# A change to a kernel

A Trainium2 kernel in Tile for eight cores. Each change is traced through the code before it is run; then its result is given, and at the end why.

## The inputs

From the reference program:

~~~python
D_MODEL = 2048
BATCH = 1
SEQ = 256
DEPTH = 2
BLOCK_Q = 128
RMS_EPS = 1e-6
ROPE_THETA = 10000.0
MASK_VALUE = -1e30
DA_HEADS = 8
DA_QK_DIM = 128
DA_V_DIM = 2 * DA_QK_DIM
DA_WIDTH = DA_HEADS * DA_V_DIM
LAMBDA_STD = 0.1
SB_HEADS = 16
SB_HEAD_DIM = 128
SB_WIDTH = SB_HEADS * SB_HEAD_DIM
SEGMENT_SIZES = (
    2 * DA_HEADS * DA_QK_DIM,
    2 * DA_HEADS * DA_QK_DIM,
    DA_WIDTH,
    DA_WIDTH,
    SB_WIDTH,
    SB_WIDTH,
    SB_WIDTH,
    SB_WIDTH,
    D_MODEL,
    D_MODEL,
)
IN_COLS = sum(SEGMENT_SIZES)
kernel_name = "hybrid_diffattn_stickbreaking_gated"
_drawn_inputs = setup_float32
def setup_float32(seed: int = 0) -> dict:
    key = jax.random.key(0)
    ks = jax.random.split(key, 13)
    f32 = jnp.float32
    x = jax.random.normal(ks[0], (BATCH, SEQ, D_MODEL), f32)
    norm_gain = 1.0 + 0.02 * jax.random.normal(ks[1], (DEPTH, D_MODEL), f32)
    w_in = jax.random.normal(ks[2], (DEPTH, D_MODEL, IN_COLS), f32) * D_MODEL ** -0.5
    qk_q_gain = 1.0 + 0.02 * jax.random.normal(ks[3], (DEPTH, DA_QK_DIM), f32)
    qk_k_gain = 1.0 + 0.02 * jax.random.normal(ks[4], (DEPTH, DA_QK_DIM), f32)
    lambda_q1 = LAMBDA_STD * jax.random.normal(ks[5], (DEPTH, DA_QK_DIM), f32)
    lambda_k1 = LAMBDA_STD * jax.random.normal(ks[6], (DEPTH, DA_QK_DIM), f32)
    lambda_q2 = LAMBDA_STD * jax.random.normal(ks[7], (DEPTH, DA_QK_DIM), f32)
    lambda_k2 = LAMBDA_STD * jax.random.normal(ks[8], (DEPTH, DA_QK_DIM), f32)
    subln_gain = 1.0 + 0.02 * jax.random.normal(ks[9], (DEPTH, DA_V_DIM), f32)
    w_branch_a = jax.random.normal(ks[10], (DEPTH, DA_WIDTH, D_MODEL), f32) * DA_WIDTH ** -0.5
    w_branch_b = jax.random.normal(ks[11], (DEPTH, SB_WIDTH, D_MODEL), f32) * SB_WIDTH ** -0.5
    w_out = jax.random.normal(ks[12], (DEPTH, D_MODEL, D_MODEL), f32) * D_MODEL ** -0.5
    return {"x": x, "norm_gain": norm_gain, "w_in": w_in,
            "qk_q_gain": qk_q_gain, "qk_k_gain": qk_k_gain,
            "lambda_q1": lambda_q1, "lambda_k1": lambda_k1,
            "lambda_q2": lambda_q2, "lambda_k2": lambda_k2,
            "subln_gain": subln_gain, "w_branch_a": w_branch_a,
            "w_branch_b": w_branch_b, "w_out": w_out}
def setup_float32(seed=0):
    import zlib
    import numpy as np
    out = dict(_drawn_inputs(seed))
    spreads = {}
    factors = {'norm_gain': 3.514,
     'qk_q_gain': 8.0,
     'qk_k_gain': 8.0,
     'lambda_k2': 7.793,
     'subln_gain': 8.0}
    for name, (base, spread) in spreads.items():
        noise = np.random.default_rng([zlib.crc32(name.encode()), seed]).standard_normal(out[name].shape)
        drawn = base * np.exp(spread * noise) if base else spread * noise
        out[name] = __import__('jax').numpy.asarray(drawn.astype(out[name].dtype))
    for name, factor in factors.items():
        out[name] = (out[name] * factor).astype(out[name].dtype)
    return out
def setup_inputs():
    return {k: jnp.asarray(v).astype(jnp.bfloat16) for k, v in setup_float32(0).items()}
~~~

## The kernel

This version passes the check below.

~~~python
import math
import ml_dtypes
import numpy as np
import concourse.bass as bass
from concourse import mybir
F32 = mybir.dt.float32
F32R = mybir.dt.float32r
F16 = mybir.dt.float16
BF = mybir.dt.bfloat16
I32 = mybir.dt.int32
AF = mybir.ActivationFunctionType
OP = mybir.AluOpType
AX = mybir.AxisListType
PE, ACT, DVE, POOL, SP = (
    mybir.EngineType.PE,
    mybir.EngineType.Activation,
    mybir.EngineType.DVE,
    mybir.EngineType.Pool,
    mybir.EngineType.SP,
)
EPS = 1e-6
NEG = -1e30
SCALE = 128**-0.5
def input_shard_spec():
    c = ("core_a", "core_b", "hbm")
    return {
        "w_branch_a": (None, None, c),
        "w_branch_b": (None, None, c),
        "w_out": (None, None, c),
    }
def _tables():
    d = 128
    inv = np.exp(-(np.arange(0, d, 2, dtype=np.float32) / d) * np.float32(math.log(10000.0))).astype(np.float32)
    ang = np.arange(256, dtype=np.float32)[:, None] * inv[None, :]
    cos, sin = np.cos(ang).astype(np.float32), np.sin(ang).astype(np.float32)
    t = np.stack([np.concatenate([cos, cos], 1), np.concatenate([-sin, sin], 1)], 1)
    return np.ascontiguousarray(t.reshape(2, 128, 2, 128).transpose(1, 0, 2, 3)).astype(np.float32)
def _consts():
    i = np.arange(128)
    ident = np.eye(128, dtype=np.float32)
    causal = np.where(i[None, :] <= i[:, None], 0.0, NEG).astype(np.float32)
    strict_t = np.where(i[:, None] < i[None, :], 0.0, NEG).astype(np.float32)
    tri = np.where(i[:, None] >= i[None, :], -1.0, 0.0).astype(np.float32)
    ones = -np.ones((128, 128), np.float32)
    f32 = np.ascontiguousarray(np.stack([ident, tri, ones], 1))
    bf = np.ascontiguousarray(np.stack([ident, causal, strict_t], 1)).astype(ml_dtypes.bfloat16)
    return f32, bf
def kernel(tc, ins, outs):
    nc = tc.nc
    pid = nc.sync.partition_id()
    cos_sin = nc.inline_tensor(_tables(), name="rope_tables")
    f32c, bfc = _consts()
    const_np = nc.inline_tensor(f32c, name="const_mats")
    const_bf = nc.inline_tensor(bfc, name="const_bf")
    nc.scalar.preload_act_table_set("natural_log_exp_and_others")
    from contextlib import ExitStack
    with ExitStack() as st:
        one = st.enter_context(tc.tile_pool(name="one", bufs=1))
        wp = st.enter_context(tc.tile_pool(name="wp", bufs=16))
        tp2 = st.enter_context(tc.tile_pool(name="tp2", bufs=6))
        w32p = st.enter_context(tc.tile_pool(name="w32p", bufs=4))
        wk = st.enter_context(tc.tile_pool(name="wk", bufs=1))
        wk2 = st.enter_context(tc.tile_pool(name="wk2", bufs=2))
        sm = st.enter_context(tc.tile_pool(name="sm", bufs=4))
        ps = st.enter_context(tc.tile_pool(name="ps", bufs=1, space=bass.MemoryType.PSUM))
        def ptile(tag, shape=(128, 512), dt=F32, bufs=2):
            return ps.tile(list(shape), dt, tag=tag, name=tag, bufs=bufs)
        hg16 = [one.tile([128, 8, 256], F16, name=f"hg16_{b}") for b in range(2)]
        hg32 = [one.tile([128, 8, 257], F32R, name=f"hg32_{b}") for b in range(2)]
        gua = [one.tile([128, 8, 256], F16, name=f"gua{b}") for b in range(2)]
        gub = [one.tile([128, 8, 256], F16, name=f"gub{b}") for b in range(2)]
        gy = [one.tile([128, 8, 256], F16, name=f"gy{b}") for b in range(2)]
        gx = [t[:].bitcast(BF) for t in gua]
        G = [list(range(8))]
        NS = 4 * 3 + 4 + 2 + 2
        shared = [t[:] for grp in (hg16, hg32, gua, gub, gy) for t in grp]
        cc = st.enter_context(tc.collective(replica_groups=G, shared_outs=shared, sems=NS))
        st.enter_context(tc.manual_schedule(engines={PE, SP, POOL}))
        sems = list(cc.sems)
        def bcast(dst, src):
            s = sems.pop(0)
            inc = cc.remote_dma_broadcast_einops(dst, src, remote_sem=s, repeat="R p f -> S p R f")
            cc.wait_inc(s, inc, acquire=[dst])
        xt = [wp.tile([128, 2048], BF, tag="w", name=f"xt{b}") for b in range(2)]
        cm = one.tile([128, 3, 128], F32, name="cm")
        bmat = one.tile([128, 3, 128], BF, name="bmat")
        grow = one.tile([32, 128], BF, name="grow")
        grow2 = one.tile([14, 128], BF, name="grow2")
        cs = one.tile([128, 2, 2, 128], F32, name="cs")
        xo_in = one.tile([128, 2, 256], BF, name="xo_in")
        gains = one.tile([128, 2, 256], BF, name="gains")
        nc.scalar.dma_start(grow[:], ins["norm_gain"].rearrange("l (k p) -> (l k) p", p=128))
        nc.scalar.dma_start(cm[:, 0, :], const_np[:, 0, :])
        for b in range(2):
            for hf in range(2):
                nc.sync.dma_start(
                    xt[b][:, hf * 1024 : (hf + 1) * 1024],
                    ins["x"][0, b * 128 : (b + 1) * 128, hf * 1024 : (hf + 1) * 1024],
                )
        def load_late():
            for i, name in enumerate(("qk_q_gain", "qk_k_gain")):
                nc.sync.dma_start(
                    gains[:, i, :], ins[name].rearrange("l c -> (l c)").unsqueeze(0).to_broadcast([128, 256])
                )
            nc.sync.dma_start(cs[:], cos_sin[:, :, :, :])
            nc.sync.dma_start(cm[:, 1:3, :], const_np[:, 1:3, :])
            nc.sync.dma_start(bmat[:], const_bf[:, :, :])
            nc.sync.dma_start(
                grow2[0:2, :], ins["norm_gain"][1, bass.ds(pid * 256, 256)].rearrange("(j p) -> j p", p=128)
            )
            nc.sync.dma_start(grow2[2:6, :], ins["subln_gain"].rearrange("l (j p) -> (l j) p", p=128))
            for i, name in enumerate(("lambda_q1", "lambda_q2", "lambda_k1", "lambda_k2")):
                nc.sync.dma_start(grow2[6 + 2 * i : 8 + 2 * i, :], ins[name][:, :])
            nc.sync.dma_start(
                xo_in[:], ins["x"][0][:, bass.ds(pid * 256, 256)].rearrange("(b p) n -> p b n", p=128)
            )
        def seg_load(l, a, b2, nm):
            tiles = []
            for i in range(4):
                t = wp.tile([128, 4, 512], BF, tag="w", name=f"w{nm}{l}_{i}")
                for j, s in enumerate((a, b2)):
                    nc.sync.dma_start(
                        t[:, :, j * 256 : (j + 1) * 256],
                        ins["w_in"][l][i * 512 : (i + 1) * 512, bass.ds(pid * 256 + s * 2048, 256)].rearrange(
                            "(k p) n -> p k n", p=128
                        ),
                    )
                tiles.append(t)
            return tiles
        SEG = dict(qk=(0, 1), sqk=(4, 5), v=(2, 6), z=(3, 7), g=(9, 8))
        W = [{}, {}]
        def load(l, nm):
            if nm in SEG:
                W[l][nm] = seg_load(l, *SEG[nm], nm)
                return
            W[l][nm] = []
            if nm == "ab":
                for i in range(4):
                    t = wp.tile([128, 2, 4, 256], BF, tag="w", name=f"wab{l}_{i}")
                    for j, n2 in enumerate(("w_branch_b", "w_branch_a")):
                        nc.sync.dma_start(
                            t[:, j], ins[n2][l][i * 512 : (i + 1) * 512, :].rearrange("(k p) n -> p k n", p=128)
                        )
                    W[l][nm].append(t)
            else:
                for i in range(2):
                    t = wp.tile([128, 8, 256], BF, tag="w", name=f"wo{l}_{i}")
                    for j in range(2):
                        nc.sync.dma_start(
                            t[:, j * 4 : (j + 1) * 4],
                            ins["w_out"][l][i * 1024 + j * 512 : i * 1024 + (j + 1) * 512, :].rearrange(
                                "(k p) n -> p k n", p=128
                            ),
                        )
                    W[l][nm].append(t)
        def convert(l):
            W[l]["qk32"] = []
            for i in range(4):
                t = w32p.tile([128, 4, 512], F32R, tag="w32", name=f"w32_{l}_{i}")
                for k in range(4):
                    if k % 2:
                        nc.scalar.copy(t[:, k, :], W[l]["qk"][i][:, k, :])
                    else:
                        nc.vector.tensor_copy(t[:, k, :], W[l]["qk"][i][:, k, :])
                W[l]["qk32"].append(t)
        ident = cm[:, 0, :]
        id16 = one.tile([128, 128], F16, name="id16")
        idb, mcaus, mstrict = bmat[:, 0, :], bmat[:, 1, :], bmat[:, 2, :]
        tri, nones = cm[:, 1, :], cm[:, 2, :]
        mean256 = one.tile([128, 128], F32R, name="mean256")
        gT = one.tile([128, 16], F32, name="gT")
        g2T = one.tile([128, 14], F32, name="g2T")
        gown = g2T[:, 0:2]
        growf = one.tile([32, 128], F32, name="growf")
        grow2f = one.tile([14, 128], F32, name="grow2f")
        epst = one.tile([128, 1], F32, name="epst")
        nc.vector.memset(epst[:], EPS)
        xoT = [one.tile([128, 256], F32, name=f"xoT{b}") for b in range(2)]
        NR = {}
        rstd, rp, eprp, ss = {}, {}, {}, {}
        def prep(b):
            ss[b] = sm.tile([128, 2], F32, tag="ss0", name="ss0")
            junk = tp2.tile([128, 512], BF, tag="t2k", name="junk")
            nc.scalar.activation(junk[:], xt[b][:, 0:512], AF.Square, accum_out=ss[b][:, 0:1])
            v = sm.tile([128, 1], F32, tag="v0", name="v0")
            nc.vector.tensor_scalar(v[:], ss[b][:, 0:1], 1.0 / 512, EPS, OP.mult, OP.add)
            nc.scalar.activation(v[:], v[:], AF.Ln)
            rs = sm.tile([128, 1], F32, tag="rs0", name="rs0")
            nc.scalar.activation(rs[:], v[:], AF.Exp, scale=-0.5)
            r = one.tile([128, 1], F32, name=f"rp{b}")
            nc.vector.tensor_scalar(r[:].bitcast(I32), rs[:].bitcast(I32), 0x7F800000, None, OP.bitwise_and)
            rp[b] = r
            dg = wk2.tile([128, 128], BF, tag="diag", name="diag")
            nc.vector.tensor_scalar(dg[:], ident, r[:], None, OP.mult)
            if b == 0:
                nc.vector.tensor_copy(growf[:], grow[:])
                gps = ptile("ov", bufs=1)
                nc.tensor.transpose(gps[:, 0:32], growf[:], cm[0:32, 0, 0:32])
                nc.vector.tensor_copy(gT[:], gps[:, 0:16])
            for i in range(4):
                tp = ptile("tr")
                for k in range(4):
                    kk = i * 4 + k
                    nc.tensor.matmul(
                        tp[:, k * 128 : (k + 1) * 128], xt[b][:, kk * 128 : (kk + 1) * 128], dg[:],
                        start=True, stop=True,
                    )
                nc.vector.tensor_tensor(
                    hg32[b][:, 2 * i : 2 * i + 2, 0:256].rearrange("p r (j t) -> p r j t", j=2),
                    tp[:].rearrange("p (r j t) -> p r j t", r=2, j=2),
                    gT[:, i * 4 : i * 4 + 4].rearrange("p (r j) -> p r j", r=2).unsqueeze(3)
                    .to_broadcast([128, 2, 2, 128]), OP.mult,
                )
        def prep16(b):
            for i in range(4):
                nc.scalar.copy(hg16[b][:, 2 * i : 2 * i + 2, :], hg32[b][:, 2 * i : 2 * i + 2, 0:256].bitcast(F32))
        def exact(b):
            r = rp[b]
            nc.scalar.activation(junkl[:, 0:1536], xt[b][:, 512:2048], AF.Square, accum_out=ss[b][:, 1:2])
            e = one.tile([128, 1], F32, name=f"eprp{b}")
            nc.vector.tensor_scalar(e[:], r[:], r[:], EPS, OP.mult, OP.mult)
            eprp[b] = e
            sv = sm.tile([128, 1], F32, tag="sv", name="sv")
            nc.vector.tensor_tensor(sv[:], ss[b][:, 0:1], ss[b][:, 1:2], OP.add)
            nc.vector.tensor_scalar(sv[:], sv[:], r[:], r[:], OP.mult, OP.mult)
            nc.vector.tensor_scalar(sv[:], sv[:], 1.0 / 2048, e[:], OP.mult, OP.add)
            nc.scalar.activation(sv[:], sv[:], AF.Ln)
            rd = one.tile([128, 1], F32, name=f"rstd0_{b}")
            nc.scalar.activation(rd[:], sv[:], AF.Exp, scale=-0.5)
            rstd[0, b] = rd
        def rows(l, b):
            n = 2 if l == 0 else 1
            dg = wk2.tile([128, 2, 128], F32, tag="dgr", name="dgr", bufs=1)
            for i, c in enumerate((rstd[l, b], rp[b])[:n]):
                nc.vector.tensor_scalar(dg[:, i], ident, c[:], None, OP.mult)
            tp = ptile("tr")
            nc.tensor.matmul(tp[:, 0 : n * 128], nones, dg[:, 0:n], start=True, stop=True)
            NR[l, b] = one.tile([128, n, 128], F32, name=f"NR{l}{b}")
            nc.vector.tensor_copy(NR[l, b][:], tp[:, 0 : n * 128].rearrange("p (n t) -> p n t", n=n))
        def late_consts():
            nc.vector.tensor_copy(id16[:], ident)
            nc.vector.tensor_scalar(mean256[:], nones, -1.0 / 256, None, OP.mult)
            nc.vector.tensor_copy(grow2f[:], grow2[:])
            gps = ptile("ov", bufs=1)
            nc.tensor.transpose(gps[:, 0:14], grow2f[:], cm[0:14, 0, 0:14])
            nc.vector.tensor_copy(g2T[:], gps[:, 0:14])
            lp = sm.tile([128, 4], F32, tag="lp", name="lp", bufs=1)
            nc.vector.tensor_tensor(lp[:], g2T[:, 6:10], g2T[:, 10:14], OP.mult)
            nc.tensor.matmul(gps[:, 16:20], nones, lp[:], start=True, stop=True)
            le = sm.tile([128, 4], F32, tag="le", name="le", bufs=1)
            nc.scalar.activation(le[:], gps[:, 16:20], AF.Exp, scale=-1.0)
            for l in range(2):
                li = 0.8 - 0.6 * math.exp(-0.3 * l)
                nlam[l] = one.tile([128, 1], F32, name=f"nlam{l}")
                nc.vector.tensor_tensor(nlam[l][:], le[:, 2 + l : 3 + l], le[:, l : l + 1], OP.subtract)
                nc.vector.tensor_scalar(nlam[l][:], nlam[l][:], li, None, OP.subtract)
                nsg[l] = one.tile([128, 2], F32, name=f"nsg{l}")
                nc.vector.tensor_scalar(nsg[l][:], g2T[:, 2 + 2 * l : 4 + 2 * l], li - 1.0, None, OP.mult)
        def own_x():
            for b in range(2):
                tp = ptile("tr")
                for j in range(2):
                    nc.tensor.matmul(
                        tp[:, j * 128 : (j + 1) * 128], xo_in[:, b, j * 128 : (j + 1) * 128], idb, start=True, stop=True
                    )
                nc.vector.tensor_copy(xoT[b][:], tp[:, 0:256])
        CT, ST, nsg, nlam = {}, {}, {}, {}
        def tables(l):
            gf = sm.tile([128, 2, 128], F32, tag="gf", name="gf", bufs=1)
            nc.gpsimd.tensor_scalar(gf[:, 0], gains[:, 0, l * 128 : (l + 1) * 128], SCALE, None, OP.mult)
            nc.gpsimd.tensor_copy(gf[:, 1], gains[:, 1, l * 128 : (l + 1) * 128])
            for b in range(2):
                CT[l, b] = one.tile([128, 2, 128], F32, name=f"CT{l}{b}")
                ST[l, b] = one.tile([128, 2, 128], F32, name=f"ST{l}{b}")
                for i in range(2):
                    nc.gpsimd.tensor_tensor(CT[l, b][:, i, :], cs[:, b, 0, :], gf[:, i], OP.mult)
                    nc.gpsimd.tensor_tensor(ST[l, b][:, i, 0:64], cs[:, b, 1, 0:64], gf[:, i, 64:128], OP.mult)
                    nc.gpsimd.tensor_tensor(ST[l, b][:, i, 64:128], cs[:, b, 1, 64:128], gf[:, i, 0:64], OP.mult)
        def h16(b, k):
            return hg16[b][:, k // 2, (k % 2) * 128 : (k % 2) * 128 + 128]
        def h32(b, k):
            return hg32[b][:, k // 2, (k % 2) * 128 : (k % 2) * 128 + 128]
        def chunk(t, k):
            return t[:, k // 2, (k % 2) * 128 : (k % 2) * 128 + 128]
        def projT(b, wt):
            p = ptile("pj", bufs=3)
            for k in range(16):
                for g in range(4):
                    nc.tensor.matmul(
                        p[:, g * 128 : (g + 1) * 128], wt[k // 4][:, k % 4, g * 128 : (g + 1) * 128], h16(b, k),
                        start=(k == 0 and g == 0), stop=(k == 15 and g == 3), skip_group_check=True,
                    )
            return p
        KT, SKT, V = {}, {}, {}
        for l in range(2):
            KT[l] = wk.tile([128, 2, 256], F32, tag="KT", name="KT")
            SKT[l] = wk.tile([128, 2, 256], F16, tag="SKT", name="SKT")
            V[l] = wk.tile([128, 2, 512], F16, tag="V", name="V")
        class Blk:
            def __init__(s, l, b):
                s.l, s.b, s.nk = l, b, b + 1
                s.tok = slice(b * 128, (b + 1) * 128)
            def Q(s, *others):
                blks = (s,) + others
                for t in blks:
                    t.qp = ptile("pj", bufs=3)
                for i in range(4):
                    for t in blks:
                        for k in range(4 * i, 4 * i + 4):
                            nc.tensor.matmul(
                                t.qp[:], h32(t.b, k), W[s.l]["qk32"][i][:, k % 4, :], start=(k == 0), stop=(k == 15)
                            )
            def R(s):
                l, b = s.l, s.b
                sred = sm.tile([128, 1], F32, tag="sred", name="sred")
                nc.vector.tensor_reduce(
                    sred[:], hg32[b][:, :, 256:257].bitcast(F32).rearrange("p r o -> p (r o)"), AX.X, OP.add
                )
                nc.vector.tensor_scalar(sred[:], sred[:], -1.0 / 2048, eprp[b][:], OP.mult, OP.add)
                nc.scalar.activation(sred[:], sred[:], AF.Ln)
                rd = one.tile([128, 1], F32, name=f"rstd1_{b}")
                nc.scalar.activation(rd[:], sred[:], AF.Exp, scale=-0.5)
                rstd[l, b] = rd
                rows(l, b)
            def QP(s):
                l, b, p = s.l, s.b, s.qp
                r = rstd[l, b]
                r2 = sm.tile([128, 1], F32, tag="r2", name="r2")
                nc.vector.tensor_scalar(r2[:], r[:], r[:], 1.0 / 128, OP.mult, OP.mult)
                sqj = wk.tile([128, 128], F32, tag="sqj", name="sqj")
                ss4 = sm.tile([128, 4], F32, tag="ss4", name="ss4")
                for g in range(4):
                    nc.scalar.activation(
                        sqj[:], p[:, g * 128 : (g + 1) * 128], AF.Square, accum_out=ss4[:, g : g + 1]
                    )
                nc.vector.tensor_scalar(ss4[:], ss4[:], r2[:], EPS, OP.mult, OP.add)
                nc.scalar.activation(ss4[:], ss4[:], AF.Ln)
                r4 = sm.tile([128, 4], F32, tag="r4", name="r4")
                nc.scalar.activation(r4[:], ss4[:], AF.Exp, scale=-0.5)
                nc.vector.tensor_scalar(r4[:], r4[:], r[:], None, OP.mult)
                qn = tp2.tile([128, 4, 128], F32, tag="t2k", name="qn")
                nc.vector.tensor_tensor(
                    qn[:], p[:].rearrange("p (g d) -> p g d", g=4), r4[:].unsqueeze(2).to_broadcast([128, 4, 128]),
                    OP.mult,
                )
                ta = tp2.tile([128, 4, 128], F32, tag="t2k", name="ta")
                tb = tp2.tile([128, 4, 128], F32, tag="t2k", name="tb")
                def v4(t):
                    return t[:].rearrange("p (i m) d -> p i m d", i=2)
                ct, sn = CT[l, b], ST[l, b]
                nc.vector.tensor_tensor(
                    v4(ta), v4(qn), ct[:].unsqueeze(2).to_broadcast([128, 2, 2, 128]), OP.mult
                )
                for lo, ro in ((0, 64), (64, 0)):
                    nc.vector.tensor_tensor(
                        v4(tb)[:, :, :, lo : lo + 64], v4(qn)[:, :, :, ro : ro + 64],
                        sn[:, :, lo : lo + 64].unsqueeze(2).to_broadcast([128, 2, 2, 64]), OP.mult,
                    )
                nc.vector.tensor_tensor(ta[:], ta[:], tb[:], OP.add)
                s.qr = ta
            def QT(s):
                tp = ptile("tr")
                for g in range(4):
                    nc.tensor.transpose(tp[:, g * 128 : (g + 1) * 128], s.qr[:, g], ident)
                s.qT = wk2.tile([128, 2, 128], F32, tag="qT", name="qT")
                nc.vector.tensor_copy(s.qT[:], tp[:, 0:256].rearrange("p (m t) -> p m t", m=2))
                nc.scalar.copy(KT[s.l][:, :, s.tok], tp[:, 256:512].rearrange("p (m t) -> p m t", m=2))
            def DS(s):
                l, b, N, kT = s.l, s.b, s.nk * 128, KT[s.l]
                sc = ptile("sc")
                scv = sc[:, 0 : 2 * N].rearrange("p (m k) -> p m k", m=2)
                for m in range(2):
                    nc.tensor.matmul(scv[:, m, :], s.qT[:, m, :], kT[:, m, 0:N], start=(m == 0), stop=False,
                                     skip_group_check=True)
                    nc.tensor.matmul(scv[:, m, b * 128 : N], idb, mcaus, start=False, stop=(m == 1),
                                     skip_group_check=True)
                mx = sm.tile([128, 2], F32, tag="mx", name="mx")
                nc.vector.tensor_reduce(mx[:], scv, AX.X, OP.max, negate=True)
                pr = tp2.tile([128, 2, 256], F32, tag="t2k", name="pr")
                s2 = sm.tile([128, 2], F32, tag="s2", name="s2")
                for m in range(2):
                    nc.scalar.activation(
                        pr[:, m, 0:N], scv[:, m, :], AF.Exp, bias=mx[:, m : m + 1], accum_out=s2[:, m : m + 1]
                    )
                rc = sm.tile([128, 2], F32, tag="rc", name="rc")
                nc.vector.reciprocal(rc[:], s2[:])
                nc.vector.tensor_scalar(pr[:, 1, 0:N], pr[:, 1, 0:N], rc[:, 1:2], nlam[l][:], OP.mult, OP.mult)
                s.a16 = wk2.tile([128, 256], F16, tag="a16", name="a16")
                nc.vector.scalar_tensor_tensor(
                    s.a16[:, 0:N], pr[:, 0, 0:N], rc[:, 0:1], pr[:, 1, 0:N], OP.mult, OP.add
                )
            def AT(s):
                N = s.nk * 128
                tp = ptile("tr", (128, 512), F16)
                for kt in range(s.nk):
                    nc.tensor.transpose(tp[:, kt * 128 : (kt + 1) * 128], s.a16[:, kt * 128 : (kt + 1) * 128], id16[:])
                s.aT = wk2.tile([128, 256], F16, tag="aT", name="aT")
                nc.vector.tensor_copy(s.aT[:, 0:N], tp[:, 0:N])
            def K(s):
                s.kp = projT(s.b, W[s.l]["sqk"])
            def KP(s):
                p = s.kp
                nr = NR[s.l, s.b][:, 0:1, :].to_broadcast([128, 2, 128])
                s.sqT = wk2.tile([128, 2, 128], F16, tag="sqT", name="sqT")
                nc.vector.scalar_tensor_tensor(
                    s.sqT[:], p[:, 0:256].rearrange("p (m t) -> p m t", m=2), -SCALE, nr, OP.mult, OP.mult
                )
                nc.vector.scalar_tensor_tensor(
                    SKT[s.l][:, :, s.tok], p[:, 256:512].rearrange("p (m t) -> p m t", m=2), -1.0, nr, OP.mult, OP.mult
                )
            def SS(s):
                b, nk, N, skT = s.b, s.nk, s.nk * 128, SKT[s.l]
                s.sc = sc = ptile("sc")
                scv = sc[:, 0 : 2 * N].rearrange("p (h k q) -> p h k q", h=2, k=nk)
                for h in range(2):
                    for kt in range(nk):
                        diag = kt == b
                        nc.tensor.matmul(
                            scv[:, h, kt], skT[:, h, kt * 128 : (kt + 1) * 128], s.sqT[:, h, :],
                            start=(h == 0 and kt == 0), stop=False, skip_group_check=True,
                        )
                        if diag:
                            nc.tensor.matmul(scv[:, h, kt], idb, mstrict, start=False, stop=(h == 1),
                                             skip_group_check=True)
                zc = tp2.tile([128, 512], F32, tag="t2k", name="zc")
                nc.vector.tensor_scalar(zc[:, 0 : 2 * N], sc[:, 0 : 2 * N], 40.0, None, OP.min)
                nc.scalar.activation(zc[:, 0 : 2 * N], zc[:, 0 : 2 * N], AF.Exp)
                nc.scalar.activation(zc[:, 0 : 2 * N], zc[:, 0 : 2 * N], AF.Ln, bias=1.0)
                s.spt = tp2.tile([128, 512], F32, tag="t2k", name="spt")
                nc.vector.tensor_tensor(s.spt[:, 0 : 2 * N], zc[:, 0 : 2 * N], sc[:, 0 : 2 * N], OP.max)
            def SC(s):
                nk, N, sc = s.nk, s.nk * 128, s.sc
                scv = sc[:, 0 : 2 * N].rearrange("p (h k q) -> p h k q", h=2, k=nk)
                spv = s.spt[:, 0 : 2 * N].rearrange("p (h k q) -> p h k q", h=2, k=nk)
                for h in range(2):
                    for kt in range(nk):
                        nc.tensor.matmul(scv[:, h, kt], tri, spv[:, h, kt], start=False, stop=False,
                                         skip_group_check=True)
                        if kt == 0 and nk == 2:
                            nc.tensor.matmul(scv[:, h, 0], nones, spv[:, h, 1], start=False, stop=False,
                                             skip_group_check=True)
                s.wT = wk.tile([128, 512], F16, tag="wT", name="wT")
                nc.scalar.activation(s.wT[:, 0 : 2 * N], sc[:, 0 : 2 * N], AF.Exp)
            def Vp(s):
                p = ptile("pj", bufs=3)
                for k in range(16):
                    nc.tensor.matmul(p[:], h16(s.b, k), W[s.l]["v"][k // 4][:, k % 4, :], start=(k == 0),
                                     stop=(k == 15))
                nc.scalar.activation(V[s.l][:, s.b, :], p[:], AF.Copy, scale=rstd[s.l, s.b][:])
            def OUT(s):
                nk, vv = s.nk, V[s.l]
                wv = s.wT[:, 0 : 2 * nk * 128].rearrange("p (h k q) -> p h k q", h=2, k=nk)
                s.ov = ov = ptile("ov", bufs=1)
                for h in range(2):
                    for kt in range(nk):
                        nc.tensor.matmul(
                            ov[:, 256 + h * 128 : 384 + h * 128], vv[:, kt, 256 + h * 128 : 384 + h * 128],
                            wv[:, h, kt], start=(kt == 0), stop=(kt == nk - 1),
                        )
                for j in range(2):
                    for kt in range(nk):
                        nc.tensor.matmul(
                            ov[:, j * 128 : (j + 1) * 128], vv[:, kt, j * 128 : (j + 1) * 128],
                            s.aT[:, kt * 128 : (kt + 1) * 128], start=(kt == 0), stop=(kt == nk - 1),
                        )
                s.oj = wk.tile([128, 256], F32R, tag="oj", name="oj")
                nc.scalar.activation(s.oj[:], ov[:, 0:256], AF.Square)
            def RO(s):
                tp = ptile("tr")
                for j in range(2):
                    nc.tensor.matmul(tp[:, 0:128], mean256[:], s.oj[:, j * 128 : (j + 1) * 128], start=(j == 0),
                                     stop=(j == 1))
                ro = wk.tile([128, 128], F32, tag="ro", name="ro")
                nc.scalar.activation(ro[:], tp[:, 0:128], AF.Ln, bias=epst[:])
                nc.scalar.activation(ro[:], ro[:], AF.Exp, scale=-0.5)
                s.on = wk.tile([128, 2, 128], F32, tag="on", name="on")
                nc.vector.tensor_tensor(
                    s.on[:], s.ov[:, 0:256].rearrange("p (j t) -> p j t", j=2),
                    ro[:].unsqueeze(1).to_broadcast([128, 2, 128]), OP.mult,
                )
            def sig(s, p, out):
                z = tp2.tile([128, 512], F32, tag="t2k", name="z")
                nc.vector.tensor_tensor(
                    z[:].rearrange("p (g t) -> p g t", g=4), p[:].rearrange("p (g t) -> p g t", g=4),
                    NR[s.l, s.b][:, 0:1, :].to_broadcast([128, 4, 128]), OP.mult,
                )
                nc.vector.tensor_scalar(out[:], z[:], 40.0, None, OP.min)
                nc.scalar.activation(out[:], out[:], AF.Exp)
                nc.scalar.activation(out[:], out[:], AF.Ln, bias=1.0)
                nc.scalar.activation(out[:], out[:], AF.Exp, scale=-1.0)
                return z
            def Z(s):
                p = projT(s.b, W[s.l]["z"])
                nz = tp2.tile([128, 512], F32, tag="t2k", name="nz")
                z = s.sig(p, nz)
                s.sz = wk.tile([128, 512], F32, tag="sz", name="sz")
                nc.vector.scalar_tensor_tensor(
                    s.sz[:, 256:512], z[:, 256:512], -1.0, nz[:, 256:512], OP.mult, OP.mult
                )
                for j in range(2):
                    nc.vector.scalar_tensor_tensor(
                        s.sz[:, j * 128 : (j + 1) * 128], z[:, j * 128 : (j + 1) * 128], nsg[s.l][:, j : j + 1],
                        nz[:, j * 128 : (j + 1) * 128], OP.mult, OP.mult,
                    )
            def U(s):
                b = s.b
                pay = wk.tile([128, 256], F16, tag="payb", name="payb")
                nc.vector.tensor_tensor(pay[:], s.ov[:, 256:512], s.sz[:, 256:512], OP.mult)
                bcast(gub[b][:], pay[:])
                pay = wk.tile([128, 256], F16, tag="paya", name="paya")
                nc.vector.tensor_tensor(pay[:], s.on[:].rearrange("p j t -> p (j t)"), s.sz[:, 0:256], OP.mult)
                bcast(gua[b][:], pay[:])
            def Gt(s):
                p = projT(s.b, W[s.l]["g"])
                s.gg = wk.tile([128, 512], F32, tag="gg", name="gg")
                s.sig(p, s.gg)
            def B(s):
                b, wt = s.b, W[s.l]["ab"]
                p = ptile("pj", bufs=3)
                for i, src in enumerate((gub, gua)):
                    for k in range(16):
                        for j in range(2):
                            nc.tensor.matmul(
                                p[:, i * 256 + j * 128 : i * 256 + (j + 1) * 128],
                                wt[k // 4][:, i, k % 4, j * 128 : (j + 1) * 128], chunk(src[b], k),
                                start=(i == 0 and k == 0 and j == 0), stop=(i == 1 and k == 15 and j == 1),
                                skip_group_check=True,
                            )
                yt = tp2.tile([128, 512], F32, tag="t2k", name="yt")
                nc.vector.tensor_tensor(yt[:], p[:], s.gg[:], OP.mult)
                pay = wk2.tile([128, 256], F16, tag="payy", name="payy")
                nc.vector.tensor_tensor(pay[:], yt[:, 0:256], yt[:, 256:512], OP.add)
                bcast(gy[b][:], pay[:])
            def Bh(s, j):
                b, wt = s.b, W[s.l]["ab"]
                p = ptile("pj", bufs=3)
                for i, src in enumerate((gub, gua)):
                    for k in range(16):
                        nc.tensor.matmul(
                            p[:, i * 128 : (i + 1) * 128], wt[k // 4][:, i, k % 4, j * 128 : (j + 1) * 128],
                            chunk(src[b], k), start=(k == 0), stop=(k == 15),
                        )
                yt = tp2.tile([128, 2, 128], F32, tag="t2k", name="yt")
                nc.vector.tensor_tensor(
                    yt[:], p[:, 0:256].rearrange("p (i t) -> p i t", i=2),
                    s.gg[:].rearrange("p (i j t) -> p i j t", i=2, j=2)[:, :, j], OP.mult,
                )
                pay = wk2.tile([128, 128], F16, tag="payh", name="payh")
                nc.vector.tensor_tensor(pay[:], yt[:, 0], yt[:, 1], OP.add)
                bcast(gy[b][:, :, j * 128 : (j + 1) * 128], pay[:])
            def O(s):
                b, wt = s.b, W[s.l]["o"]
                p = ptile("pj", bufs=3)
                for k in range(16):
                    for j in range(2):
                        nc.tensor.matmul(
                            p[:, j * 128 : (j + 1) * 128], wt[k // 8][:, k % 8, j * 128 : (j + 1) * 128],
                            chunk(gy[b], k), start=(k == 0 and j == 0), stop=(k == 15 and j == 1),
                            skip_group_check=True,
                        )
                nc.vector.tensor_tensor(xoT[b][:], p[:, 0:256], xoT[b][:], OP.add)
                xs = wk.tile([128, 2, 128], F32, tag="xs", name="xs")
                nc.vector.scalar_tensor_tensor(
                    xs[:], xoT[b][:].rearrange("p (j t) -> p j t", j=2), -1.0,
                    NR[0, b][:, 1:2, :].to_broadcast([128, 2, 128]), OP.mult, OP.mult,
                )
                pay = wk.tile([128, 256], F16, tag="payx", name="payx")
                s.pay32 = wk.tile([128, 257], F32R, tag="payx32", name="payx32")
                for j in range(2):
                    nc.scalar.activation(pay[:, j * 128 : (j + 1) * 128], xs[:, j], AF.Copy, scale=gown[:, j : j + 1])
                    nc.vector.tensor_scalar(
                        s.pay32[:, j * 128 : (j + 1) * 128], xs[:, j], gown[:, j : j + 1], None, OP.mult
                    )
                bcast(hg16[b][:], pay[:])
                s.xq = wk.tile([128, 2, 128], F32, tag="xq", name="xq")
                nc.scalar.activation(s.xq[:], xs[:], AF.Square)
            def OS(s):
                tp = ptile("tr")
                for j in range(2):
                    nc.tensor.matmul(tp[:, 0:1], s.xq[:, j], nones[:, 0:1], start=(j == 0), stop=(j == 1))
                nc.vector.tensor_copy(s.pay32[:, 256:257].bitcast(F32), tp[:, 0:1])
                bcast(hg32[s.b][:], s.pay32[:])
            def F(s, halves):
                b, wt = s.b, W[s.l]["o"]
                n = 256 // halves
                ps_ = [ptile("pj", bufs=3) for _ in range(halves)]
                for j in range(2):
                    hf = j * halves // 2
                    nc.tensor.matmul(
                        ps_[hf][:, j * 128 - hf * n : (j + 1) * 128 - hf * n], xoT[b][:, j * 128 : (j + 1) * 128], ident,
                        start=(j == 0 or halves == 2), stop=False, skip_group_check=True,
                    )
                order = list(range(0, 16, 2)) + list(range(1, 16, 2))
                for hf, p in enumerate(ps_):
                    for k in order:
                        nc.tensor.matmul(
                            p[:, 0:n], chunk(gy[b], k), wt[k // 8][:, k % 8, hf * n : (hf + 1) * n],
                            start=False, stop=(k == 15), skip_group_check=True,
                        )
                    xf = wk2.tile([128, 256], BF, tag="xf", name="xf")
                    nc.vector.tensor_copy(xf[:, 0:n], p[:, 0:n])
                    bcast(gx[b][:, :, hf * n : (hf + 1) * n], xf[:, 0:n])
                nc.sync.dma_start(
                    outs[0][0, b * 128 : (b + 1) * 128, :].rearrange("p (r f) -> p r f", r=8), gx[b]
                )
        a0, a1, c0, c1 = Blk(0, 0), Blk(0, 1), Blk(1, 0), Blk(1, 1)
        load(0, "qk")
        junkl = wp.tile([128, 2048], BF, tag="w", name="junkl")
        load_late()
        prep(0)
        prep(1)
        convert(0)
        prep16(0)
        exact(0)
        exact(1)
        for nm in ("sqk", "v", "z", "g", "ab", "o"):
            load(0, nm)
        tables(0)
        a0.Q(a1)
        prep16(1)
        a0.QP()
        a0.K()
        late_consts()
        rows(0, 0)
        rows(0, 1)
        a0.KP()
        a1.QP()
        a1.K()
        own_x()
        a1.KP()
        tables(1)
        a0.QT(); a0.SS()
        a0.Vp()
        a1.QT(); a0.DS(); a0.SC(); a1.SS()
        a1.Vp()
        a1.DS(); a0.AT(); a0.OUT(); a1.SC()
        a0.Z()
        a0.RO(); a0.U(); a1.AT()
        a1.Z()
        a1.OUT()
        a0.Gt()
        a1.RO(); a1.U()
        for nm in ("sqk", "qk", "v", "z", "g", "ab", "o"):
            load(1, nm)
        a0.B()
        a1.Gt()
        a0.O()
        convert(1)
        a1.B()
        a0.OS()
        c0.K()
        c0.R()
        a1.O()
        c0.KP()
        c0.Q()
        a1.OS()
        c0.QP(); c0.SS()
        c0.Vp()
        c0.SC(); c0.QT()
        c1.K()
        c1.R(); c1.KP()
        c0.DS(); c1.SS()
        c1.Vp()
        c0.AT(); c0.OUT(); c1.SC()
        c1.Q()
        c0.RO(); c1.QP()
        c0.Z()
        c0.U()
        c1.QT()
        c1.DS()
        c1.Z()
        c1.AT(); c1.OUT()
        c0.Gt()
        c1.RO(); c1.U()
        c0.B()
        c1.Gt()
        c1.Bh(0)
        c1.Bh(1)
        c0.F(1)
        c1.F(2)
~~~

## The check

Each version is built for the chip and then run in the instruction-level simulator with its race detector on. The run must end, and the outputs must be finite and agree with the reference within bounds. A version can fail by a data race, a semaphore race, a deadlock, NaN or inf, wrong values, a read of memory that it has not written, or a refusal by the build. The simulator fills memory that was never written with NaN and refuses most reads of bytes that still belong to an earlier tile. Tile gives a tile its slot at its first write; tiles of one tag take their slots in the order in which the code first writes them, while other ready work may be reordered; a deadlock over slots is found when the kernel is built.

## Change 1, to the kernel above

~~~diff
--- before.py
+++ after.py
@@ -47,7 +47,6 @@
     return f32, bf
 def kernel(tc, ins, outs):
     nc = tc.nc
-    pid = nc.sync.partition_id()
     cos_sin = nc.inline_tensor(_tables(), name="rope_tables")
     f32c, bfc = _consts()
     const_np = nc.inline_tensor(f32c, name="const_mats")
@@ -92,11 +91,9 @@
         nc.scalar.dma_start(grow[:], ins["norm_gain"].rearrange("l (k p) -> (l k) p", p=128))
         nc.scalar.dma_start(cm[:, 0, :], const_np[:, 0, :])
         for b in range(2):
-            for hf in range(2):
-                nc.sync.dma_start(
-                    xt[b][:, hf * 1024 : (hf + 1) * 1024],
-                    ins["x"][0, b * 128 : (b + 1) * 128, hf * 1024 : (hf + 1) * 1024],
-                )
+            for lo, hi in ((0, 256), (256, 1024), (1024, 2048)):
+                nc.sync.dma_start(xt[b][:, lo:hi], ins["x"][0, b * 128 : (b + 1) * 128, lo:hi])
+        pid = nc.sync.partition_id()
         def load_late():
             for i, name in enumerate(("qk_q_gain", "qk_k_gain")):
                 nc.sync.dma_start(
@@ -153,16 +150,28 @@
                             ),
                         )
                     W[l][nm].append(t)
-        def convert(l):
-            W[l]["qk32"] = []
+        def convert0():
+            W[0]["qk32"] = []
             for i in range(4):
-                t = w32p.tile([128, 4, 512], F32R, tag="w32", name=f"w32_{l}_{i}")
+                t = w32p.tile([128, 4, 512], F32R, tag="w32", name=f"w32_0_{i}")
+                w = W[0]["qk"][i]
+                nc.vector.tensor_copy(t[:, 0, :], w[:, 0, :])
+                nc.gpsimd.tensor_copy(t[:, 3, :], w[:, 3, :])
+                for k in (1, 2):
+                    nc.scalar.copy(t[:, k, :], w[:, k, :])
+                W[0]["qk32"].append(t)
+        def convert1(*idx):
+            gate = sm.tile([128, 1], F32, tag="gate", name="gate")
+            nc.gpsimd.memset(gate[:], 1.0)
+            for i in idx:
+                t = w32p.tile([128, 4, 512], F32R, tag="w32", name=f"w32_1_{i}")
+                w = W[1]["qk"][i]
                 for k in range(4):
                     if k % 2:
-                        nc.scalar.copy(t[:, k, :], W[l]["qk"][i][:, k, :])
+                        nc.scalar.activation(t[:, k, :], w[:, k, :], AF.Copy, scale=gate[:])
                     else:
-                        nc.vector.tensor_copy(t[:, k, :], W[l]["qk"][i][:, k, :])
-                W[l]["qk32"].append(t)
+                        nc.vector.tensor_scalar(t[:, k, :], w[:, k, :], gate[:], None, OP.mult)
+                W[1].setdefault("qk32", []).append(t)
         ident = cm[:, 0, :]
         id16 = one.tile([128, 128], F16, name="id16")
         idb, mcaus, mstrict = bmat[:, 0, :], bmat[:, 1, :], bmat[:, 2, :]
@@ -177,13 +186,13 @@
         nc.vector.memset(epst[:], EPS)
         xoT = [one.tile([128, 256], F32, name=f"xoT{b}") for b in range(2)]
         NR = {}
-        rstd, rp, eprp, ss = {}, {}, {}, {}
+        rstd, rp, eprp, ss, diag = {}, {}, {}, {}, {}
         def prep(b):
             ss[b] = sm.tile([128, 2], F32, tag="ss0", name="ss0")
-            junk = tp2.tile([128, 512], BF, tag="t2k", name="junk")
-            nc.scalar.activation(junk[:], xt[b][:, 0:512], AF.Square, accum_out=ss[b][:, 0:1])
+            junk = tp2.tile([128, 256], BF, tag="t2k", name="junk")
+            nc.scalar.activation(junk[:, 0:256], xt[b][:, 0:256], AF.Square, accum_out=ss[b][:, 0:1])
             v = sm.tile([128, 1], F32, tag="v0", name="v0")
-            nc.vector.tensor_scalar(v[:], ss[b][:, 0:1], 1.0 / 512, EPS, OP.mult, OP.add)
+            nc.vector.tensor_scalar(v[:], ss[b][:, 0:1], 1.0 / 256, EPS, OP.mult, OP.add)
             nc.scalar.activation(v[:], v[:], AF.Ln)
             rs = sm.tile([128, 1], F32, tag="rs0", name="rs0")
             nc.scalar.activation(rs[:], v[:], AF.Exp, scale=-0.5)
@@ -197,12 +206,14 @@
                 gps = ptile("ov", bufs=1)
                 nc.tensor.transpose(gps[:, 0:32], growf[:], cm[0:32, 0, 0:32])
                 nc.vector.tensor_copy(gT[:], gps[:, 0:16])
-            for i in range(4):
+            diag[b] = dg
+        def flip(b, *idx):
+            for i in idx:
                 tp = ptile("tr")
                 for k in range(4):
                     kk = i * 4 + k
                     nc.tensor.matmul(
-                        tp[:, k * 128 : (k + 1) * 128], xt[b][:, kk * 128 : (kk + 1) * 128], dg[:],
+                        tp[:, k * 128 : (k + 1) * 128], xt[b][:, kk * 128 : (kk + 1) * 128], diag[b][:],
                         start=True, stop=True,
                     )
                 nc.vector.tensor_tensor(
@@ -216,7 +227,7 @@
                 nc.scalar.copy(hg16[b][:, 2 * i : 2 * i + 2, :], hg32[b][:, 2 * i : 2 * i + 2, 0:256].bitcast(F32))
         def exact(b):
             r = rp[b]
-            nc.scalar.activation(junkl[:, 0:1536], xt[b][:, 512:2048], AF.Square, accum_out=ss[b][:, 1:2])
+            nc.scalar.activation(junkl[:, 0:1792], xt[b][:, 256:2048], AF.Square, accum_out=ss[b][:, 1:2])
             e = one.tile([128, 1], F32, name=f"eprp{b}")
             nc.vector.tensor_scalar(e[:], r[:], r[:], EPS, OP.mult, OP.mult)
             eprp[b] = e
@@ -230,7 +241,7 @@
             rstd[0, b] = rd
         def rows(l, b):
             n = 2 if l == 0 else 1
-            dg = wk2.tile([128, 2, 128], F32, tag="dgr", name="dgr", bufs=1)
+            dg = wk2.tile([128, 2, 128], F32, tag="dgr", name="dgr")
             for i, c in enumerate((rstd[l, b], rp[b])[:n]):
                 nc.vector.tensor_scalar(dg[:, i], ident, c[:], None, OP.mult)
             tp = ptile("tr")
@@ -300,12 +311,14 @@
             def __init__(s, l, b):
                 s.l, s.b, s.nk = l, b, b + 1
                 s.tok = slice(b * 128, (b + 1) * 128)
-            def Q(s, *others):
+            def Q(s, *others, pre=None):
                 blks = (s,) + others
                 for t in blks:
                     t.qp = ptile("pj", bufs=3)
                 for i in range(4):
                     for t in blks:
+                        if pre:
+                            pre(i, t.b)
                         for k in range(4 * i, 4 * i + 4):
                             nc.tensor.matmul(
                                 t.qp[:], h32(t.b, k), W[s.l]["qk32"][i][:, k % 4, :], start=(k == 0), stop=(k == 15)
@@ -514,10 +527,12 @@
                 p = projT(s.b, W[s.l]["g"])
                 s.gg = wk.tile([128, 512], F32, tag="gg", name="gg")
                 s.sig(p, s.gg)
-            def B(s):
+            def B(s, mid=None):
                 b, wt = s.b, W[s.l]["ab"]
                 p = ptile("pj", bufs=3)
                 for i, src in enumerate((gub, gua)):
+                    if i == 1 and mid:
+                        mid()
                     for k in range(16):
                         for j in range(2):
                             nc.tensor.matmul(
@@ -528,7 +543,7 @@
                             )
                 yt = tp2.tile([128, 512], F32, tag="t2k", name="yt")
                 nc.vector.tensor_tensor(yt[:], p[:], s.gg[:], OP.mult)
-                pay = wk2.tile([128, 256], F16, tag="payy", name="payy")
+                pay = wk.tile([128, 256], F16, tag="payy", name="payy")
                 nc.vector.tensor_tensor(pay[:], yt[:, 0:256], yt[:, 256:512], OP.add)
                 bcast(gy[b][:], pay[:])
             def Bh(s, j):
@@ -608,34 +623,40 @@
         junkl = wp.tile([128, 2048], BF, tag="w", name="junkl")
         load_late()
         prep(0)
+        flip(0, 0, 1, 2, 3)
         prep(1)
-        convert(0)
+        convert0()
+        def pre(i, b):
+            if (i, b) == (0, 0):
+                flip(1, 0, 1)
+            if (i, b) == (0, 1):
+                flip(1, 2, 3)
+        for nm in ("sqk", "v", "z", "g", "ab", "o"):
+            load(0, nm)
+        tables(0)
+        a0.Q(a1, pre=pre)
         prep16(0)
         exact(0)
         exact(1)
-        for nm in ("sqk", "v", "z", "g", "ab", "o"):
-            load(0, nm)
-        tables(0)
-        a0.Q(a1)
         prep16(1)
         a0.QP()
         a0.K()
-        late_consts()
         rows(0, 0)
         rows(0, 1)
         a0.KP()
         a1.QP()
         a1.K()
-        own_x()
         a1.KP()
         tables(1)
         a0.QT(); a0.SS()
+        late_consts()
         a0.Vp()
         a1.QT(); a0.DS(); a0.SC(); a1.SS()
         a1.Vp()
         a1.DS(); a0.AT(); a0.OUT(); a1.SC()
         a0.Z()
         a0.RO(); a0.U(); a1.AT()
+        own_x()
         a1.Z()
         a1.OUT()
         a0.Gt()
@@ -643,11 +664,11 @@
         for nm in ("sqk", "qk", "v", "z", "g", "ab", "o"):
             load(1, nm)
         a0.B()
+        convert1(0, 1)
         a1.Gt()
         a0.O()
-        convert(1)
-        a1.B()
-        a0.OS()
+        convert1(2, 3)
+        a1.B(a0.OS)
         c0.K()
         c0.R()
         a1.O()
@@ -666,13 +687,12 @@
         c0.RO(); c1.QP()
         c0.Z()
         c0.U()
-        c1.QT()
-        c1.DS()
+        c0.Gt()
+        c1.QT(); c1.DS()
         c1.Z()
         c1.AT(); c1.OUT()
-        c0.Gt()
+        c0.B()
         c1.RO(); c1.U()
-        c0.B()
         c1.Gt()
         c1.Bh(0)
         c1.Bh(1)
~~~

### Trace

**Step 1. Hunks in order.**
- `pid = nc.sync.partition_id()` moves below the x loads. Each `xt[b]` now loads as columns 0:256, 256:1024, 1024:2048.
- `convert` becomes `convert0` (DVE, ACT and Pool copies) and `convert1(*idx)`, with a new `sm` tag `gate`. Both write `w32` tiles.
- `prep` takes its statistic over 256 columns. Its transposes move to `flip`, through `diag[b]` and PSUM tag `tr`.
- `exact` squares 256:2048 into `junkl[:, 0:1792]`.
- `dgr` goes from 1 to 2 buffers.
- `Q` gains `pre`, and `B` gains `mid`.
- `payy` moves from `wk2` to `wk`.
- Main order: the layer-0 loads, `tables(0)` and `a0.Q` come before `prep16(0)` and `exact`. `late_consts` and `own_x` come later. `a0.OS` runs inside `a1.B`. `c0.Gt` and `c0.B` come earlier.

**Step 2. `pid` and the x pieces.** The first users of `pid` are in `load_late` and `seg_load`, both called after the new assignment. The three ranges cover 0..2047 with no gap. `accum_out=ss[b][:, 0:1]` covers 256 columns and `ss[b][:, 1:2]` covers 1792, which totals 2048, and the divisor 256 matches the first. The value `r` is only a power-of-two prescale, and `exact` divides it out through `e` and `rstd`. The numbers agree.

**Step 3. `convert0` and `convert1` operands.** `convert0` writes k = 0 on DVE, 3 on Pool and 1, 2 on ACT, so all four k are filled. The Pool copy runs SBUF to SBUF, so the rule against PSUM on that engine is not touched. `gate` is written by `nc.gpsimd.memset` before each use as a [128, 1] scalar, and multiplying by 1.0 preserves the weights. `setdefault("qk32", [])` appends 0, 1 and then 2, 3, which is the order that `Q` indexes.

**Step 4. `flip` inside `Q`.** Does a1's matmul read `hg32[1]` before it is written? The first trip, (i, b) = (0, 0), runs `flip(1, 0, 1)` and then a0's k = 0..3. Next, (0, 1) runs `flip(1, 2, 3)` and then a1's k = 0..3. Chunks 0..15 of block 1 are therefore all traced before a1's first `h32(1, 0)`. In a middle trip, i = 2, `pre` does nothing, and i = 3 is alike. `tr` has two banks, each emptied by a DVE multiply that waits on nothing later. The open groups sit in `pj` banks, so the start flags of `flip` clear other banks only. The dependency on `hg32[1]` holds.

**Step 5. Space.** In bytes per partition before the change: `one` about 71,412, `wp` 65,536, `tp2` 12,288, `w32p` 32,768, `wk` 17,924, `wk2` 9,216, `sm` about 1,392. The sum is 210,536. The change adds 1,024 (`dgr`) and 16 (`gate`) and removes 512 (`payy` drops one buffer), giving 211,064. Rounding small tiles up to 32 bytes adds about 1,600, for about 212,670. The Trainium skill's SBUF page gives about 208 KiB usable, which is 212,992. It fits under either count, narrowly.

**Step 6. `wp` slots, by hand.** The pool has 16 buffers and every tile uses tag "w". A slot is given at the first write, and first writes keep the code's order within a tag. The line `junkl = wp.tile(...)` still stands before `load_late()`, but it reserves nothing. The first write of `junkl` is in `exact(0)`: `nc.scalar.activation(junkl[:, 0:1792], ...)`.

Old order: xt0, xt1, four qk, `junkl` (7th), then sqk and the rest.

New order: xt0, xt1 (2), qk (6), sqk (10), v (14), z0, z1 (16, full), z2, z3, g0..g3, ab0..ab3, o0, o1 (28), then `junkl` as 29th.

So which slots come free before `junkl` gets one? From z2 to o1 there are 12 tiles to place, and `junkl` needs a 13th release.
- The qk tiles: `convert0` reads all four, with four `w32` buffers available and no wait on `exact`. Four slots come free, taken by z2, z3, g0, g1. The next tile, g2, needs another.
- xt0 and xt1: their last readers are in `exact(0)` and `exact(1)`, which read `xt[b][:, 256:2048]`. These are held until `junkl` can be written.
- sqk: the last reader is `a1.K`.
- v: the last reader is `a1.Vp`.
- z0, z1 and the converted-slot tiles: their readers are `Z` and `Gt`, later still.

**Step 7. Can `a1.K` finish without `exact`?** `pj` has 3 banks: `a0.qp`, `a1.qp` and `a0.kp`, the product of `a0.K`. `a1.K` writes a fourth, so one must be released first. `a0.qp` is released by `a0.QP`, which begins with `r = rstd[l, b]`. `a1.qp` is released by `a1.QP`, which needs `rstd[0, 1]`. `a0.kp` is released by `a0.KP`, which reads `NR[0, 0]`, built in `rows(0, 0)` from `rstd[0, 0]`. The only writer of `rstd[0, b]` is `exact(b)`: `rstd[0, b] = rd`. PE is also under `manual_schedule`, and `rows(0, 0)` precedes `a1.K` on it, so PE stops there as well. The sqk slots cannot come free first. `a1.Vp` comes later on PE and scales by the same `rstd`.

The chain closes: `exact(0)` needs a slot for `junkl`; `junkl` follows g2..o1 in the tag's order; g2 needs a slot of xt, sqk, v, z, g0 or g1; all of those wait on `exact`. ACT being reorderable does not help, because first writes within the tag keep code order. SP is under manual schedule too, and it cannot pass g2.

**Step 8. Remaining places.** `late_consts` now follows `a0.SS`, yet precedes `a0.DS` (`nlam`), `a0.AT` (`id16`), `a0.RO` (`mean256`) and `a0.Z` (`nsg`). `rows` uses `nones` from the `cm` DMA, not from `late_consts`. `own_x` precedes `a0.O`, the first reader of `xoT`.

`a0.OS` inside `a1.B` uses a `tr` bank, apart from the open `pj` group, and `s.xq` and `pay32` come from `a0.O` before it. The broadcasts number 8 in `U`, 3 in `B`, 2 in `Bh`, 2 in `O`, 2 in `OS` and 3 in `F`, which equals `NS` = 20.

`c0.B` sends into `gy[0]` only after receiving every core's c0 payload, and each of those follows that core's receipt of `hg16[0]`, sent after each `a0.O`. The earlier place of `c0.B` leaves no unread `gy[0]`.

**Step 9. Weighing.** Steps 2 to 5 and step 8 find nothing broken. Steps 6 and 7 give a cycle over "w" slots: 16 slots, 4 released early, the 21st tile g2 stuck, and the 29th, `junkl`, behind it while `exact` holds xt and withholds `rstd`. No timing escapes it, since it follows from slot order. The forecast is that the build reports a deadlock over slots before anything is simulated.

Verdict before the run: it deadlocks (chance of passing: 6 in 100).

### Result

The version deadlocked.

~~~text
concourse.bass_interp.DeadlockException: Deadlock detected!
Tile wg0_2_308 (needed by I-309, InstDMACopy from kernel.py::119) is waiting for a slot of tag 'w' of pool 'wp' (bufs=16); all of that tag's slots are held by wg0_0_302, wg0_1_305, wsqk0_0_266, wsqk0_1_269, wsqk0_2_272, wsqk0_3_275, wv0_0_278, wv0_1_281, wv0_2_284, wv0_3_287, wz0_0_290, wz0_1_293, wz0_2_296, wz0_3_299, xt0_134, xt1_135.
If the tiles on a line above must be live at the same time, raise bufs= for their tag or give some of them another tag.
Core 0, ins I-310, InstDMACopy from kernel.py::119 deadlocked waiting for instruction I-309, InstDMACopy from kernel.py::119 to start in instruction I-310
Core 0, ins I-312, InstDMACopy from kernel.py::119 deadlocked waiting for instruction I-309, InstDMACopy from kernel.py::119 to start in instruction I-312
Core 0, ins I-315, InstDMACopy from kernel.py::138 deadlocked waiting for instruction I-312, InstDMACopy from kernel.py::119 to start in instruction I-315
Core 0, ins I-315, InstDMACopy from kernel.py::138 deadlocked waiting for instruction I-313, InstDMACopy from kernel.py::119 to start in instruction I-315
Core 0, ins I-316, InstDMACopy from kernel.py::138 deadlocked waiting for instruction I-315, InstDMACopy from kernel.py::138 to start in instruction I-316
Core 0, ins I-318, InstDMACopy from kernel.py::138 deadlocked waiting for instruction I-315, InstDMACopy from kernels/tile_own_f
~~~

## Trying a fix

Steps 6 and 7 found this. wg0_2 is g2; the sixteen holders are xt0, xt1, sqk, v, z and wg0_0, wg0_1. The junkl tile is absent, as its first write is still queued behind the loads. The message is cut after I-316.

~~~diff
--- before.py
+++ after.py
@@ -622,4 +622,5 @@
         load(0, "qk")
         junkl = wp.tile([128, 2048], BF, tag="w", name="junkl")
+        nc.vector.memset(junkl[:, 0:1], 0.0)
         load_late()
         prep(0)
~~~

The memset makes junkl the seventh tile of tag w again, before any later load. Then z1, z2, z3 and g0 take the four qk slots, and g1 waits only for exact, which needs no further w slot. No space is added, and junkl is never read. What may still show is a fault that the deadlock hid: the narrow space total, or the moved layer-1 calls. Their slot and broadcast orders recount cleanly, so a pass is likely. Chance of passing: 85 in 100.

The patched version passed the check.

The run confirms that an early first write of `junkl` clears the deadlock and that no second fault stopped the check; the patched version was not run on a chip. The patch cures the fault: `exact` stays behind the loads and `a0.Q`, and no part of the change is given up. It costs one added DVE write of a column that nothing reads. The printed message runs on past I-316: it breaks off inside its line on I-318.

## Why change 1 failed

Within a tag, slots follow first writes in code order, and declaring a tile reserves nothing. A tile that gets a slot only once earlier tiles release theirs must therefore not be what lets those slots go. Before the change, `exact` was called ahead of the layer-0 loads from sqk on. That made `junkl` the seventh tile of tag "w", and the xt, qk and `junkl` slots could come free without any later weight tile.

On a chip. The build stops while the instructions are being ordered, so no program exists and nothing reaches a chip.

The trace in hindsight. The forecast was right, and steps 6 and 7 decided it: the count by first write, and the tie from each holder back to `exact`.

Recounted: 12 tiles from z2 to o1; 210,536 plus 1,024 plus 16 minus 512 bytes gives 211,064; 8+3+2+2+2+3 broadcasts give 20, equal to `NS`.

The space doubt of step 5 and the changes weighed in steps 3, 4 and 8 remained in the patched version, which passed. That settles them together for the check, though no run tested each hunk alone.

To carry over. When a call moves past a run of loads that share its pool tag, recount the slots by first write rather than by declaration. Then check whether the tiles holding slots can be released without the moved call's own result.
